# A change to a kernel

A Trainium2 kernel in raw Bass. Each change is traced through the code before it is run; then its result is given, and at the end why.

## The inputs

From the reference program:

~~~python
D_MODEL = 1024
BATCH = 1
SEQ = 1024
DEPTH = 1
CHUNK = 64
N_META = 16
HEAD_DIM = 64
SB_HEADS = 8
SWA_HEADS = 8
SWA_KV_HEADS = 2
SWA_GROUP = SWA_HEADS // SWA_KV_HEADS
SB_WIDTH = SB_HEADS * HEAD_DIM
SWA_WIDTH = SWA_HEADS * HEAD_DIM
SWA_KV_WIDTH = SWA_KV_HEADS * HEAD_DIM
MIX_WIDTH = SB_WIDTH + SWA_WIDTH
IN_WIDTH = 3 * SB_WIDTH + SWA_WIDTH + 2 * SWA_KV_WIDTH
IN_SPLITS = (SB_WIDTH, 2 * SB_WIDTH, 3 * SB_WIDTH, 3 * SB_WIDTH + SWA_WIDTH,
             3 * SB_WIDTH + SWA_WIDTH + SWA_KV_WIDTH)
SB_BLOCK = 128
WINDOW = 128
WINDOW_CHUNKS = WINDOW // CHUNK
ROPE_THETA = 10000.0
PEER_HEADS = 8
PEER_N_KEYS = 128
PEER_N_EXPERTS = PEER_N_KEYS * PEER_N_KEYS
PEER_KEY_DIM = 128
PEER_HALF = PEER_KEY_DIM // 2
PEER_TOPK = 16
PEER_TOKEN_BLOCK = 128
RMS_EPS = 1e-6
kernel_name = 'hybrid_stickbreak_swa_sink_peer_block'
_drawn_inputs = setup_inputs
def setup_inputs(seed: int = 0) -> dict:
    key = jax.random.key(seed)
    ks = jax.random.split(key, 16)
    f32 = jnp.float32
    nrm = lambda k, shape, s: jax.random.normal(k, shape, f32) * s
    return {
        'x': nrm(ks[0], (BATCH, SEQ, D_MODEL), 1.0),
        'meta_tokens': nrm(ks[1], (N_META, D_MODEL), 1.0),
        'ln_mix': 1.0 + nrm(ks[2], (DEPTH, D_MODEL), 0.02),
        'w_in': nrm(ks[3], (DEPTH, D_MODEL, IN_WIDTH), D_MODEL ** -0.5),
        'sb_out_norm': 1.0 + nrm(ks[4], (DEPTH, SB_WIDTH), 0.02),
        'swa_out_norm': 1.0 + nrm(ks[5], (DEPTH, SWA_WIDTH), 0.02),
        'sinks': nrm(ks[6], (DEPTH, SWA_HEADS), 0.5),
        'w_out': nrm(ks[7], (DEPTH, MIX_WIDTH, D_MODEL), MIX_WIDTH ** -0.5),
        'ln_ffn': 1.0 + nrm(ks[8], (DEPTH, D_MODEL), 0.02),
        'peer_query': nrm(ks[9], (DEPTH, D_MODEL, PEER_HEADS * PEER_KEY_DIM), D_MODEL ** -0.5),
        'peer_sub_keys': nrm(ks[10], (DEPTH, PEER_HEADS, 2, PEER_N_KEYS, PEER_HALF), PEER_HALF ** -0.5),
        'expert_u': nrm(ks[11], (DEPTH, PEER_N_EXPERTS, D_MODEL), D_MODEL ** -0.5),
        'expert_v': nrm(ks[12], (DEPTH, PEER_N_EXPERTS, D_MODEL), 0.1),
        'final_norm': 1.0 + nrm(ks[13], (D_MODEL,), 0.02),
    }
def setup_inputs(seed=0):
    import zlib
    import numpy as np
    out = dict(_drawn_inputs(seed))
    spreads = {}
    factors = {'sb_out_norm': 17.387,
     'swa_out_norm': 16.875,
     'sinks': 8.0,
     'ln_ffn': 30.244,
     'final_norm': 7.559}
    for name, (base, spread) in spreads.items():
        noise = np.random.default_rng([zlib.crc32(name.encode()), seed]).standard_normal(out[name].shape)
        drawn = base * np.exp(spread * noise) if base else spread * noise
        out[name] = __import__('jax').numpy.asarray(drawn.astype(out[name].dtype))
    for name, factor in factors.items():
        out[name] = (out[name] * factor).astype(out[name].dtype)
    return out
~~~

## The kernel

This version passes the check below. Parts that the changes do not touch are left out, as marked.

~~~python
from contextlib import ExitStack
import numpy as np
import concourse.bass as bass
from concourse import mybir
F32 = mybir.dt.float32
U32 = mybir.dt.uint32
ALU = mybir.AluOpType
ACT = mybir.ActivationFunctionType
AX = mybir.AxisListType
P = 128
D = 1024
SEQ = 1024
META = 16
HD = 64
HEADS = 8
PAIRS = HEADS // 2
DC = D // P
NT = SEQ // P
L = SEQ + META
QKW = 3 * P
VW = HEADS * HD + P
CHUNK = 64
WIN = META + 3 * CHUNK
PREV = META + CHUNK
KCOLS = META + CHUNK + SEQ
EPS = 1e-6
QSCALE = HD ** -0.5
NKEYS = 128
NEXP = NKEYS * NKEYS
TOPK = 16
PH = 8
K = PH * TOPK
NEG = -1e30
NB = 9
GRP = 2
NG = K // GRP
HALF = P // GRP
SEGS = []
# ... lines 39 to 43 left out
NC = _at
GW = 2 * P
def group_units(g, pairs):
    return [(i, j) for i in range(pairs) for j in list(range(2 * g + 1, -1, -1)) + [NT]]
def extent(g, j):
    return (P if j < NT else META), (P if j == 2 * g + 1 else 0), (P if 2 * g <= j < NT else 0)
FIRST_UNITS = [(p, j) for c in (0, 2) for j in (1, 0, NT) for p in (c, c + 1)]
FIRST_AT = 11
LATE = {0: (1, group_units(1, 4)), 1: (2, group_units(2, 2)), 3: (3, group_units(3, 2))}
LATE_OF = (0, 1, 1, 3, 3)
LATE_STEP = {0: (3, 2), 1: (2, 1), 3: (3, 2)}
LATE_AT = {f: [28 + LATE_STEP[f][0] * u // LATE_STEP[f][1] for u in range(len(units))]
           for f, (g, units) in LATE.items()}
LOGS, SOFT, LATER = 2, 4, 4
WEIGHTS = {f: LOGS + (step if each > 1 else 2 * step) for f, (step, each) in LATE_STEP.items()}
Z_BANKS = (2, 4, 5, 3)
ZB = len(Z_BANKS)
LKB = 6
def since(start, each, b, first):
    start += sum(each(LATE_OF[i]) for i in range(first))
    return each(first) * b + (start - each(first) * first)
def unit_base(b, first):
    return since(len(FIRST_UNITS), lambda f: len(LATE[f][1]), b, first)
def add_base(b, first):
    return since(sum(j < NT for _, j in FIRST_UNITS), lambda f: sum(j < NT for _, j in LATE[f][1]), b, first)
def out_base(b, first):
    return since(0, lambda f: LATE[f][1][-1][0] + 1, b, first)
def loads_of(f, m, units=None):
    return sum(1 + (j == NT) for _, j in LATE[f][1][m:units:LKB])
def late_units(first, group):
    return [u for u, at in enumerate(LATE_AT[first]) if at == group]
def last_of(first, i):
    return max(u for u, unit in enumerate(LATE[first][1]) if unit[0] == i)
KEY_PARTS = (((0, 2), (2, 6)), ((1, 3), (3, 7)))
QA, KA, QB, VA, KV = range(5)
UNIT_KINDS = [(m, p) for p in range(PAIRS) for m in (QA, KA, VA)] + [(KV, 0), (KV, 1)] + [(QB, p) for p in range(PAIRS)]
FRONT_KINDS = [(QB, p) for p in range(PAIRS)] + [(KV, 0)] + [(m, p) for p in range(PAIRS) for m in (QA, KA)]
CHUNKS = ([(m, p, 0, 1) for m, p in FRONT_KINDS] + [(m, p, 1, 2) for m, p in UNIT_KINDS]
          + [(m, p, 2, 4) for m, p in UNIT_KINDS])
NF = len(FRONT_KINDS)
NU = len(UNIT_KINDS)
PIECES = [(m, p, tb, c) for c, (m, p, t0, t1) in enumerate(CHUNKS) for tb in range(t0, t1)]
NP = len(PIECES)
NH = NF + 5
SPARE = NF + 11
STB = 4
STAGED = [i for i, (m, p, tb, c) in enumerate(PIECES) if m == QB or tb]
K_PIECE = {p: i for i, (m, p, tb, c) in enumerate(PIECES) if m == KA and tb == 0}
CHUNK_END = {c: i for i, (m, p, tb, c) in enumerate(PIECES)}
CHUNK_START = {c: i for i, (m, p, tb, c) in reversed(list(enumerate(PIECES)))}
CHUNK_HOME = [c if c < NF else NF + ((c - NF) % 2 if c < SPARE else 1) for c in range(len(CHUNKS))]
NEXT_CHUNK = {c: next((a for a in range(max(c + 1, NF), len(CHUNKS)) if CHUNK_HOME[a] == CHUNK_HOME[c]), None)
              for c in range(NF, len(CHUNKS))}
FRONT_AT = list(range(13)) + [14, 17, 20, 25, 26]
PIECE_AT = dict(zip(FRONT_AT, range(NH)))
NS = max(PIECE_AT) + 1
STREAM_GROUPS = ([1, 2, 4, 6, 7, 8, 9, 11, 13, 21, 23, 33, 35] + [NG + n for n in (0, 1, 4, 5, 9, 10, 17, 18, 21, 22, 25, 26, 33, 34, 43, 44, 53, 54)]
                 + [2 * NG + n for n in (0, 1, 4, 5, 9, 10, 17, 18, 21, 22, 25, 26, 33, 34, 43, 44, 51, 52)])
STREAM_AT = {n: NH + k for k, n in enumerate(STREAM_GROUPS)}
STREAM_BLOCKS = 3
SSQ_AT, KEYS_AT = (15, 12, 12), 29
def pieces_by(n):
    return NH + sum(at <= n for at in STREAM_GROUPS)
PIECE_BANK = [i % 2 for i in range(NF)] + [0, 1, 1, 0, 1] + [7] * (NP - NH)
PIECE_BEFORE = [max((j for j in range(i) if PIECE_BANK[j] == PIECE_BANK[i]), default=None) for i in range(NP)]
PARTS = [((0, 1), (1, 2), (2, 4), (4, 6), (6, 8))] + [((0, 4), (4, 8))] * (NT - 1)
def part_number(t, i):
    return sum(len(parts) for parts in PARTS[:t]) + i + 1
ONE_MORE, NARROW, WIDE = 42, 56, STREAM_BLOCKS * NG
RING = [8, 7, 0, 4, 5, 6, 2, 3]
# ... lines 114 to 124 left out
VISIT = [SLOT[:G + 1].count(slot) for G, slot in enumerate(SLOT)]
TILES = [0, 1, NT] + list(range(2, NT))
C_ID, C_TRI, C_ONES, C_M01, C_MNEG, C_PERM = (P * i for i in range(6))
C_IOTA = 6 * P
C_WM = C_IOTA + NC
C_GAIN = C_WM + 2 * WIN
C_LNM = C_GAIN + 8
C_ID64 = C_LNM + DC
C_ALL = C_ID64 + HALF
class Own:
    def __init__(self, engine, semaphore):
        self.engine, self.semaphore, self.n = engine, semaphore, 0
    def link(self, instruction):
        self.n += 1
        instruction.then_inc(self.semaphore, 1)
        self.engine.wait_ge(self.semaphore, self.n)
    def settle(self):
        if self.n:
            self.engine.wait_ge(self.semaphore, self.n)
            self.engine.sem_clear(self.semaphore)
            self.n = 0
def block_program(nc, x, meta, w_chunks, w_v, consts, rope_cs, w_out, sinks, ln_ffn, fnorm,
                  w_query, keys_t, experts, out):
    with ExitStack() as ctx:
        def sb(name, words):
            return ctx.enter_context(nc.sbuf_tensor(name, [P, words], F32))
        def sem(name):
            return ctx.enter_context(nc.semaphore(name))
        def scratch(name, shape):
            return nc.dram_tensor(name, shape, F32, kind="Internal").ap()
        def parts(region, sizes):
            at, views = 0, []
            for words in sizes:
                views.append(region[:, at:at + words])
                at += words
            return views
        def grid(view, a):
            return view.rearrange("p (a n) -> p a n", a=a)
        ps = ctx.enter_context(nc.psum_tensor("ps", [P, 8, 512], F32))
# ... lines 164 to 212 left out
        TOP_AT = 2 * 2048 + 4 * D + 512 + P + 512
# ... lines 214 to 217 left out
        hnT = grid(sq_v, DC)
        half = TOPK // 2 * NC
        eq_pT, eq_ssb = (
            grid(view[:, 0:2 * step], 2)[:, :, 0:half].rearrange("p u (k n) -> p u k n", n=NC)
            for view, step in ((pT_v, PH * NKEYS), (ssb_v, half)))
        qT = grid(qT_v, PH)
        ob = grid(qT_v[:, 0:512], 4)
# ... lines 225 to 248 left out
        q_first, (k_first_v,) = grid(hnn, PAIRS), parts(r_wk[:, TOP_AT:], [PAIRS * (GW + META)])
        k_first = grid(k_first_v, PAIRS)
        stage = [fnb[:, GW * u:GW * u + GW] for u in range(STB)]
        kb_first = r_wk[:, TOP_AT + 2 * 256 + 2 * PH * NC + 512 + 2 * K:TOP_AT + 2 * 256 + 2 * PH * NC + 512 + 4 * K]
        def chunk_home(c):
            return wchunk[CHUNK_HOME[c]]
        def chunk_loads(c):
            return sum(CHUNK_HOME[a] == CHUNK_HOME[c] for a in range(c + 1))
        def piece_sums(i, w=GW):
            return ps[:, PIECE_BANK[i], 0:w]
        def pT_of(t):
            return (grid(hnn, 8), sq) if t else (pT[:, 0, :, :], pT[:, 1, :, :])
# ... lines 261 to 268 left out
        newton = small[:, 60:64]
        qb_dram = scratch("qb_dram", [P, NT, PAIRS, P])
        kb_dram = scratch("kb_dram", [P, SEQ])
        vb_dram = scratch("vb_dram", [SEQ, P])
        oa_dram = scratch("oa_dram", [P, NT, PAIRS, P])
        xs_dram = scratch("xs_dram", [P, 4 * D])
        lq_dram = scratch("lq_dram", [P, PAIRS, SEQ])
        lkv_dram = scratch("lkv_dram", [P, PAIRS, NT, 2 * P])
        lkm_dram = scratch("lkm_dram", [P, PAIRS, META])
        lvm_dram = scratch("lvm_dram", [META, PAIRS, P])
        consts_in, side_in, wv_in = sem("consts_in"), sem("side_in"), sem("wv_in")
# ... lines 280 to 283 left out
        v_summed, v_kept, zeroed = sem("v_summed"), sem("v_kept"), sem("zeroed")
        side_out, v_out, kf_out = sem("side_out"), sem("v_out"), sem("kf_out")
        chunk_in = [sem(f"chunk_in{i}") for i in range(NF + 2)]
        stage_out = [sem(f"stage_out{i}") for i in range(STB)]
        proj_summed, proj_kept, turn_done, rope_done = (
            sem("proj_summed"), sem("proj_kept"), sem("turn_done"), sem("rope_done"))
        oa_first, fo_out = sem("oa_first"), sem("fo_out")
        kb_out, idx_half = sem("kb_out"), sem("idx_half")
        ob_kept, ob_summed, ob_scaled, ob_added = sem("ob_kept"), sem("ob_summed"), sem("ob_scaled"), sem("ob_added")
        q0_kept, key0_done, key0_kept = sem("q0_kept"), sem("key0_done"), sem("key0_kept")
# ... lines 294 to 301 left out
        tile_in, score_done, max_ready, exp_ready, p_ready = (
            sem("tile_in"), sem("score_done"), sem("max_ready"), sem("exp_ready"), sem("p_ready"))
# ... lines 304 to 324 left out
        def gate(eng, name, semaphore, value):
            eng.wait_ge(semaphore, value)
            eng.sem_inc(passed[name], 1)
        N_SIDE = 3
        block = ctx.enter_context(nc.Block())
        @block.sync
        def _(sp_eng):
            e = sp_eng
            def load_x(n):
                rows = x[n * P:n * P + P, :] if n < NT else meta
                e.dma_start(xt_of[n][0:rows.shape[0], :], rows).then_inc(x_in[n], 16)
            def load_chunk(c):
                m, p, t0, t1 = CHUNKS[c]
                e.dma_start(chunk_home(c), w_chunks[PAIRS * m + p]).then_inc(chunk_in[CHUNK_HOME[c]], 16)
            rope_of = rope_cs.rearrange("p (a n) -> p a n", a=2)
# ... lines 340 to 344 left out
            for c in range(1, 7):
                load_chunk(c)
                load_x(c + 1)
                if c == 4:
                    e.dma_start(cs_of[:, :, :], rope_of[:, :, 0:WIN]).then_inc(tile_in, 16)
            load_chunk(7)
            e.dma_start(sinkb[:, :], sinks.partition_broadcast(P)).then_inc(side_in, 16)
            load_chunk(8)
            e.dma_start(wv[:, :, :], w_v).then_inc(wv_in, 16)
            for c in range(9, NF + 2):
                load_chunk(c)
            e.dma_start(keysT[:, :, :], keys_t).then_inc(side_in, 16)
            e.dma_start(lnb[:, :], ln_ffn.partition_broadcast(P)).then_inc(side_in, 16)
            e.dma_start(hs[:, :], x[0:P, :]).then_inc(hs_in, 16)
            e.sem_inc(h2_free, 1)
            def store_piece(i):
                m, p, tb, c = PIECES[i]
                t0 = GW * tb
                e.wait_ge(proj_kept, i + 1)
                if m == KA and tb == 0:
                    e.dma_start(lkv_dram[:, p, 0:2, 0:P], grid(k_first[:, p, 0:GW], 2)).then_inc(kf_out, 16)
                    e.dma_start(lkm_dram[:, p, :], k_first[:, p, GW:GW + META]).then_inc(kf_out, 16)
                elif m == KV and tb == 0:
                    e.dma_start(kb_dram[:, 0:GW], kb_first).then_inc(kb_out, 16)
                elif m != QA or tb:
                    s = STAGED.index(i)
                    of, out_ = stage[s % STB], stage_out[s % STB]
                    if m == KV and p == 0:
                        e.dma_start(kb_dram[:, t0:t0 + GW], of).then_inc(out_, 16)
                    elif m == KV:
                        e.dma_start(vb_dram[t0:t0 + GW, :].rearrange("(n p) c -> p n c", p=P), grid(of, 2)).then_inc(out_, 16)
                    elif m == QB and tb == 0:
                        e.dma_start(qb_dram[:, 1, p, :], of[:, 0:P]).then_inc(out_, 16)
                    elif m == QB:
                        e.dma_start(qb_dram[:, 2 * tb:2 * tb + 2, p, :], grid(of, 2)).then_inc(out_, 16)
                    elif m == QA:
                        e.dma_start(lq_dram[:, p, t0:t0 + GW], of).then_inc(out_, 16)
                    else:
                        half = P * (m == VA)
                        e.dma_start(lkv_dram[:, p, 2 * tb:2 * tb + 2, half:half + P], grid(of, 2)).then_inc(out_, 16)
            def stored(n):
                for m in range(STB):
                    e.wait_ge(stage_out[m], 16 * sum(i < n for i in STAGED[m::STB]))
            def load_window(t):
                t0 = P * t - CHUNK
                e.dma_start(qb_v, qb_dram[:, t, :, :].rearrange("p i n -> p (i n)")).then_inc(tile_in, 16)
                e.dma_start(kbcur[:, META:WIN], kb_dram[:, t0:t0 + 3 * CHUNK]).then_inc(tile_in, 16)
                e.dma_start(cs_of[:, :, META:WIN], rope_of[:, :, META + P * t:WIN + P * t]).then_inc(tile_in, 16)
                e.dma_start(vprev[META:PREV, :], vb_dram[t0:t0 + CHUNK, :]).then_inc(tile_in, 16)
                e.dma_start(vown[:, :], vb_dram[P * t:P * t + P, :]).then_inc(tile_in, 16)
            def load_first_half(t):
                e.dma_start(oa_v, oa_dram[:, t, :, :].rearrange("p i n -> p (i n)")).then_inc(oa_in, 16)
            def load_rows(t):
                e.dma_start(hs[:, :], x[bass.ds(t * P, P), :]).then_inc(hs_in, 16)
            for s in range(NS + 1):
                if s - 1 in PIECE_AT:
                    i = PIECE_AT[s - 1]
                    c = PIECES[i][3]
                    if c in NEXT_CHUNK:
                        e.wait_ge(proj_summed, i + 1)
                        load_chunk(NEXT_CHUNK[c])
                    store_piece(i)
                if s == 9:
                    e.wait_ge(xT_ready, len(TILES))
                    e.dma_start(xs_dram, r_uv[:, 4 * D:8 * D]).then_inc(xs_out, 16)
                    e.wait_ge(proj_summed, 8)
                    for c in (4, 5, 6, 7, 0, 1, 2, 3):
                        e.dma_start(wout[:, c, :], w_out[:, c, :]).then_inc(wout_in, 16)
                if s == 13:
                    e.wait_ge(v_kept, 3)
                    for p in range(PAIRS):
                        e.dma_start(lkv_dram[:, p, 0:2, P:2 * P], vall[:, 0:2, P * p:P * p + P]).then_inc(v_out, 16)
                    e.dma_start(lvm_dram[:, :, :].rearrange("m i n -> m (i n)"), vall[0:META, 2, 0:512]).then_inc(v_out, 16)
                    e.dma_start(vb_dram[0:P, :], vown[:, :]).then_inc(side_out, 16)
                    e.dma_start(vb_dram[P:2 * P, :], vall[:, 1, 512:VW]).then_inc(side_out, 16)
                    e.wait_ge(v_summed, 3)
                    e.wait_ge(proj_summed, 11)
# ... lines 422 to 427 left out
                if s == 21:
                    gate(e, "sp", mix_done, 4)
                    stored(NF)
                    e.wait_ge(side_out, 16 * 2)
                    e.wait_ge(kb_out, 16)
                    load_window(1)
                    e.wait_ge(fo_out, 16 * PAIRS)
                    load_first_half(1)
            def piece_moves(n0, n1):
                for n in STREAM_GROUPS:
                    if n0 <= n < n1:
                        i = STREAM_AT[n]
                        c = PIECES[i][3]
                        if CHUNK_END[c] == i and NEXT_CHUNK[c] is not None:
                            gate(e, "sp", proj_summed, i + 1)
                            load_chunk(NEXT_CHUNK[c])
                        store_piece(i)
            def load_group(first, u):
                return 28 if u < LKB else LATE_AT[first][u - LKB] + WEIGHTS[first] + 1
            def late_moves(b, first):
                g, units = LATE[first]
                ub, ob_ = unit_base(b, first), out_base(b, first)
                pairs = units[-1][0] + 1
                def pair_of(i):
                    return bass.ds(2 * (b - first) + i, 1) if first else slice(i, i + 1)
                def load_queries(i):
                    e.dma_start(lq[:, i % 2:i % 2 + 1, :], lq_dram[:, pair_of(i), GW * g:GW * g + GW]
                                ).then_inc(lq_in[i % 2], 16)
                def store_out(i):
                    gate(e, "sp", lo_ready, ob_ + i + 1)
                    p = 2 * (b - first) + i if first else i
                    e.dma_start(oa_dram[:, 2 * g:2 * g + 2, p, :], grid(lo[:, i % 2, :], 2)).then_inc(lo_out[i % 2], 16)
                gate(e, "sp", mix_done, 4 * b + 8)
                if b < STREAM_BLOCKS:
                    stored(pieces_by(NG * b + (11 if b else 16)))
                load_queries(0)
                if pairs > 2:
                    load_queries(1)
                at = NG * b + (11 if b else 16)
                for u, (i, j) in enumerate(units):
                    m = u % LKB
                    if u >= 2:
                        piece_moves(at, NG * b + load_group(first, u))
                        at = NG * b + load_group(first, u)
                    if u == 2:
                        if pairs == 2:
                            if b < STREAM_BLOCKS:
                                stored(pieces_by(at))
                            load_queries(1)
                        gate(e, "sp", qT_done, PH * b + 2 * PH)
                    if u >= LKB:
                        gate(e, "sp", lw_used, ub + u - LKB + 1)
                    if j < NT:
                        e.dma_start(grid(lkv[m], 1), lkv_dram[:, pair_of(i), j:j + 1, :].rearrange("p o j c -> p (o j) c")
                                    ).then_inc(lkv_in[m], 16)
                    else:
                        e.dma_start(grid(lkv[m][:, 0:META], 1), lkm_dram[:, pair_of(i), :]).then_inc(lkv_in[m], 16)
                        e.dma_start(grid(lkv[m][0:META, P:2 * P], 1), lvm_dram[:, pair_of(i), :]
                                    ).then_inc(lkv_in[m], 16)
                    for p in range(pairs):
                        if u == last_of(first, p) + LKB:
                            if p + 2 < pairs:
                                load_queries(p + 2)
                            store_out(p)
                if b == 0:
                    gate(e, "sp", rows_used, NB + max(G for G in range(K) if SLOT[G] in (2, 3)) + 1)
                    e.dma_start(r_uv[:, 4 * D:8 * D], xs_dram).then_inc(xs_in, 16)
                piece_moves(at, NG * b + NG)
                if b == STREAM_BLOCKS - 1:
                    stored(NP)
                    e.dma_start(fnb[:, :], fnorm.partition_broadcast(P)).then_inc(fnb_in, 16)
                gate(e, "sp", lw_used, ub + len(units))
                load_window(b + 2)
                for p in range(pairs):
                    if last_of(first, p) + LKB >= len(units):
                        store_out(p)
                gate(e, "sp", lo_out[0], 8 * (ob_ + pairs))
                gate(e, "sp", lo_out[1], 8 * (ob_ + pairs))
                load_first_half(b + 2)
            def store_block(b):
                e.wait_ge(out_ready, b + 1)
                e.dma_start(out[P * b:P * b + P, :], h2cur[:, :]).then_inc(out_done, 16)
            for b in range(NT):
                if 0 < b < STREAM_BLOCKS:
                    e.wait_ge(h3_ready, b + 1)
                    e.dma_start(hnn[:, :], fnorm.partition_broadcast(P)).then_inc(gain_in, 16)
                    piece_moves(NG * b, NG * b + 2)
                if b:
# ... lines 516 to 537 left out
        def _(pool):
# ... lines 539 to 541 left out
            def add_to(acc, sp, c0, own):
                if own:
                    i = g.tensor_copy(acc[:, :, c0:c0 + P], sp[:, :, c0:c0 + P])
                if c0 + own < GW:
                    i = g.tensor_tensor(acc[:, :, c0 + own:GW], acc[:, :, c0 + own:GW], sp[:, :, c0 + own:GW], ALU.add)
                return i
# ... lines 548 to 552 left out
            def late_add(b, first, u):
                g_, units = LATE[first]
                i, j = units[u]
                if j < NT:
                    r, c0, own = extent(g_, j)
                    gate(pool, "pool", ltri_done, unit_base(b, first) + u + 1)
                    add_to(lacc, lsp3[u % 3], c0, own).then_inc(lacc_ready, 1)
# ... lines 560 to 562 left out
            gate(pool, "pool", v_summed, 3)
            gate(pool, "pool", proj_summed, NF)
            gate(pool, "pool", lw_used, len(FIRST_UNITS))
            def add_group(b, late, u):
                at = NG * b + LATE_AT[late][u] + LATER + 4
                return LATE_AT[late][u] + LATER + (3 if NARROW <= at < WIDE else 4)
            def gathers_of(b, late=None):
                for k in range(K):
# ... lines 571 to 575 left out
                    G = K * b + k
                    if BEFORE[G] is not None:
                        gate(pool, "pool", rows_used, NB + BEFORE[G] + 1)
                    elif SLOT[G] == 1:
                        gate(pool, "pool", proj_summed, NF + NU)
                    elif G < K:
                        if SLOT[G] == 2:
# ... lines 583 to 595 left out
        def _(act):
# ... lines 597 to 600 left out
            def log_exp_table():
                act.sem_inc(passed["act"], 1)
                a.preload_act_table_set("natural_log_exp_and_others")
            def rsqrt_of(r, sums, n):
                link(a.activation(r, sums, ACT.Ln, scale=1.0 / n, bias=epscol[0:r.shape[0], :]))
                return a.activation(r, r, ACT.Exp, scale=-0.5)
            def rsqrt_mean(r, sums, n):
                log_exp_table()
                return rsqrt_of(r, sums, n)
            act.wait_ge(eps_set, 1)
            log_exp_table()
            def square_rows(k):
                n = TILES[k]
                rows = P if n < NT else META
                act.wait_ge(x_in[n], 16)
                link(a.activation(pT_v[0:rows, D * (k % 2):D * (k % 2) + D], xt_of[n][0:rows, :], ACT.Square,
                                  accum_out=nssq[0:rows, k:k + 1]))
                rsqrt_of(nr[0:rows, k:k + 1], nssq[0:rows, k:k + 1], D).then_inc(squared, 1)
            def keep_values(k):
                n, rows = ((0, P), (1, P), (2, META))[k]
                act.wait_ge(v_summed, k + 1)
                if k == 2:
                    far, cut = ps[HALF:HALF + META, 6, :], VW // 2
                    a.activation(vall[0:META, 2, 0:cut], ps[0:META, 7, 0:cut], ACT.Copy)
                    a.activation(vall[0:META, 2, cut:512], far[:, 0:512 - cut], ACT.Copy)
                    act.wait_ge(zeroed, 2)
                    a.activation(vprev[0:META, :], far[:, 512 - cut:VW - cut], ACT.Copy).then_inc(v_kept, 1)
                else:
                    a.activation(vall[0:rows, n, 0:512], ps[0:rows, 7, :], ACT.Copy)
                    own_values = (vown[:, :], vall[:, 1, 512:VW])[k]
                    a.activation(own_values, ps[0:rows, 6, 0:P], ACT.Copy).then_inc(v_kept, 1)
            for k in range(5):
                square_rows(k)
            def keep_piece(i):
                m, p, tb, c = PIECES[i]
                scale = QSCALE if m in (QA, QB) else 1.0
                w = GW + META if m == KA and tb == 0 else GW
                sums = piece_sums(i, w)
                if tb == 0 and m in (QA, KA):
                    into = (q_first if m == QA else k_first)[:, p, :]
                elif tb == 0 and m == KV:
                    into = kb_first
                else:
                    s = STAGED.index(i)
                    into = stage[s % STB]
                    if s >= STB:
                        gate(act, "act", stage_out[s % STB], 16 * (s // STB))
                act.wait_ge(proj_summed, i + 1)
                if m == QB and tb == 0:
                    a.activation(qb[:, p, :], sums[:, 0:P], ACT.Copy, scale=scale)
                    into, sums = into[:, 0:P], sums[:, P:GW]
                if m == KV and tb == 0:
                    a.activation(kbcur[:, META + CHUNK:WIN], sums[:, 0:P], ACT.Copy)
                    a.activation(kbcur[:, 0:META], piece_sums(i, GW + META)[:, GW:GW + META], ACT.Copy)
                a.activation(into, sums, ACT.Copy, scale=scale).then_inc(proj_kept, 1)
            def unit_logs(u, az, z):
                link(a.activation(az, z, ACT.Abs))
                link(a.activation(az, az, ACT.Exp, scale=-1.0))
                a.activation(az, az, ACT.Ln, bias=1.0).then_inc(llog_ready, 1)
            def bank(u, r, c0):
                return grid(ps[0:r, Z_BANKS[u % ZB], :], 2)[:, :, c0:GW]
            def first_logs(u):
                p, j = FIRST_UNITS[u]
                r, c0, own_ = extent(0, j)
                if u >= 2:
                    gate(act, "act", lsp_ready, u - 1)
                act.wait_ge(lz_ready, u + 1)
                unit_logs(u, grid(faz[0:r, u % 2, :], 2)[:, :, c0:GW], bank(u, r, c0))
            def first_weights(u):
                p, j = FIRST_UNITS[u]
                r, c0, own_ = extent(0, j)
                if u >= 2:
                    gate(act, "act", lw_used, u - 1)
                act.wait_ge(ltri_done, u + 1)
                a.activation(grid(fw[0:r, u % 2, :], 2)[:, :, c0:GW], bank(u, r, c0), ACT.Exp).then_inc(lw_ready, 1)
            def late_logs(b, first, u):
                ub = unit_base(b, first)
                r, c0, own_ = extent(LATE[first][0], LATE[first][1][u][1])
                if u >= 3:
                    gate(act, "act", ltri_done, ub + u - 2)
                    gate(act, "act", lacc_ready, add_base(b, first) + sum(x < NT for _, x in LATE[first][1][:u - 2]))
                act.wait_ge(lz_ready, ub + u + 1)
                unit_logs(u, lsp3[u % 3][0:r, :, c0:GW], bank(u, r, c0))
            def late_weights(b, first, u):
                ub = unit_base(b, first)
                r, c0, own_ = extent(LATE[first][0], LATE[first][1][u][1])
                if u >= 2:
                    gate(act, "act", lw_used, ub + u - 1)
                act.wait_ge(ltri_done, ub + u + 1)
                a.activation(lw[u % 2][0:r, :, c0:GW], bank(u, r, c0), ACT.Exp).then_inc(lw_ready, 1)
# ... lines 691 to 795 left out
            def finish(b):
                if b == NT - 1:
                    log_exp_table()
                act.wait_ge(h3_ready, b + 2)
                link(a.activation(qT_v[:, :], h2cur[:, :], ACT.Square, accum_out=r4[:, 0:1]))
                if b < NT - 1:
                    log_exp_table()
                rsqrt_of(r4[:, 1:2], r4[:, 0:1], D).then_inc(h3_squared, 1)
            def experts_of(b, more, late=None):
                for n in range(NG):
# ... lines 806 to 817 left out
                    if n in (own_at if b else own_first):
                        tile_step((own_at if b else own_first)[n], b)
                    if late is not None and (late_units(late, n - WEIGHTS[late]) or late_units(late, n - LOGS)):
                        log_exp_table()
                        for u in late_units(late, n - WEIGHTS[late]):
# ... lines 823 to 830 left out
        def _(dve):
# ... lines 832 to 838 left out
            def polish(r, sums, n):
                rows, w = r.shape
                m, q = (newton[0:rows, w * i:w * i + w] for i in range(2))
                v.tensor_scalar(m, sums, 1.0 / n, EPS, ALU.mult, ALU.add)
                link(v.tensor_tensor(q, r, r, ALU.mult))
                link(v.tensor_tensor(q, q, m, ALU.mult))
                link(v.tensor_scalar(q, q, -0.5, 1.5, ALU.mult, ALU.add))
                link(v.tensor_tensor(r, r, q, ALU.mult))
            def norm_rows(k):
                n = TILES[k]
                rows = P if n < NT else META
                dve.wait_ge(squared, k + 1)
                polish(nr[0:rows, k:k + 1], nssq[0:rows, k:k + 1], D)
                v.tensor_scalar(xt_of[n][0:rows, :], xt_of[n][0:rows, :], nr[0:rows, k:k + 1], None, ALU.mult
                                ).then_inc(scaled, 1)
            def keep_turned(k):
                n = TILES[k]
                rows = P if n < NT else META
                if n < 2 or n == NT:
                    at = P * n if n < NT else GW
                    into = xn0[:, :, at:at + rows]
# ... lines 860 to 876 left out
            def softplus(u, sp, az, z, c0, own_):
                i = v.scalar_tensor_tensor(out=sp[:, :, c0:GW], in0=z, scalar=0.0, in1=az, op0=ALU.max, op1=ALU.add)
                if own_:
                    link(i)
                    i = v.tensor_tensor(sp[:, :, c0:c0 + P], sp[:, :, c0:c0 + P],
                                        mask01.unsqueeze(1).to_broadcast([P, 2, P]), ALU.mult)
                i.then_inc(lsp_ready, 1)
            def bank(u, r, c0):
                return grid(ps[0:r, Z_BANKS[u % ZB], :], 2)[:, :, c0:GW]
            def first_softplus(u):
                p, j = FIRST_UNITS[u]
                r, c0, own_ = extent(0, j)
                if u >= 2:
                    gate(dve, "dve", ltri_done, u - 1)
                    gate(dve, "dve", lacc_ready, sum(x < NT for _, x in FIRST_UNITS[:u - 1]))
                dve.wait_ge(llog_ready, u + 1)
                softplus(u, lsp[0:r, u % 2, :, :], grid(faz[0:r, u % 2, :], 2)[:, :, c0:GW], bank(u, r, c0), c0, own_)
            def first_out(p):
                base = GW * (p % 2)
                v.tensor_copy(oa[:, p, :], ps[:, 7, base:base + P])
                v.tensor_copy(fo[:, p, :], ps[:, 7, base + P:base + GW]).then_inc(oa_first, 1)
            def late_softplus(b, first, u):
                g, units = LATE[first]
                r, c0, own_ = extent(g, units[u][1])
                sp = lsp3[u % 3][0:r, :, :]
                dve.wait_ge(llog_ready, unit_base(b, first) + u + 1)
                softplus(u, sp, sp[:, :, c0:GW], bank(u, r, c0), c0, own_)
            def late_out(b, first, i):
                if i >= 2:
                    dve.wait_ge(lo_out[i % 2], 8 * (out_base(b, first) + i - i % 2))
                dve.wait_ge(lw_used, unit_base(b, first) + last_of(first, i) + 1)
                v.tensor_copy(lo[:, i % 2, :], ps[:, 6, GW * (i % 2):GW * (i % 2) + GW]).then_inc(lo_ready, 1)
            def spread(into, of, n0, n1):
                for q in range(GRP):
                    for j in range(GRP):
                        last = v.tensor_copy(
                            into[HALF * q:HALF * q + HALF, n0:n1].rearrange("p (m j) -> p m j", j=GRP)[:, :, j],
                            of[HALF * j:HALF * j + HALF, n0:n1].rearrange("p (m q) -> p m q", q=GRP)[:, :, q])
                return last
            def repeat_rows():
                for q in range(GRP):
                    for j in range(GRP):
                        last = v.tensor_copy(hnrep[HALF * q:HALF * q + HALF, j, :], hnn[HALF * j:HALF * j + HALF, :])
                link(last)
            def top8(values, places, scores, rows):
                for row in rows:
                    last = v.max(values[:, row, 0:8], scores[:, row, :])
                link(last)
                for row in rows:
                    last = v.max_index(places[:, row, 0:8], values[:, row, 0:8], scores[:, row, :])
                link(last)
            def next8(values, places, scores, rows):
                for row in rows:
                    last = v.match_replace(scores[:, row, :], values[:, row, 0:8], scores[:, row, :], -3e38)
                link(last)
                for row in rows:
                    last = v.max(values[:, row, 8:16], scores[:, row, :])
                link(last)
                for row in rows:
                    last = v.max_index(places[:, row, 8:16], values[:, row, 8:16], scores[:, row, :])
                link(last)
            def top16(values, places, scores, rows):
                top8(values, places, scores, rows)
                next8(values, places, scores, rows)
            def look_up(h, half0, halves, eq):
                cols = slice(TOPK // 2 * half0, TOPK // 2 * (half0 + halves))
                link(v.tensor_copy(posf[:, h, cols], pos[:, h, cols]))
                every = [P, halves, TOPK // 2, NC]
                eq = eq[:, 0:halves]
                link(v.tensor_tensor(eq, iota.unsqueeze(1).unsqueeze(1).to_broadcast(every),
                                     grid(posf[:, h, cols], halves).unsqueeze(3).to_broadcast(every), ALU.is_equal))
                link(v.tensor_tensor(eq, eq, ci[:, h, :].unsqueeze(1).unsqueeze(1).to_broadcast(every), ALU.mult))
                link(v.tensor_reduce(grid(idxf3[:, h, cols], halves), eq, AX.X, ALU.add))
            dve.wait_ge(side_in, 16 * N_SIDE)
            def tile_step(step, t):
# ... lines 952 to 964 left out
                elif step == "mask":
                    dve.wait_ge(score_done, t + 1)
                    if t >= 2 and t - 2 < len(LATE_OF):
                        first = LATE_OF[t - 2]
                        stored = out_base(t - 2, first) + LATE[first][1][-1][0] + 1
                        dve.wait_ge(lo_out[0], 8 * stored)
                        dve.wait_ge(lo_out[1], 8 * stored)
                    m = winmask[:, 0 if t == 0 else 1, :]
                    for i in range(4):
# ... lines 974 to 1062 left out
                elif step[0] == "top":
                    if t == 0 and step[1] == 0:
                        gate(dve, "dve", key0_kept, 1)
                    elif step[1] % 4 == 0 or (t, step[1]) == (0, 1):
                        gate(dve, "dve", key_kept, 4 * t + 2 + 2 * (step[1] // 4))
                    top16(topv, topi, s_all, (step[1], PH + step[1]))
# ... lines 1069 to 1101 left out
            for s in range(max(at0) + 1):
# ... lines 1103 to 1110 left out
                if s in at0:
                    if at0[s] == ("top", 0):
                        dve.wait_ge(kf_out, 16 * 2 * PAIRS)
                        dve.wait_ge(kb_out, 16)
                    if at0[s] == "repeat":
                        dve.wait_ge(proj_summed, NF)
                        dve.wait_ge(hn_ready, 2)
                        repeat_rows()
                    else:
                        tile_step(at0[s], 0)
            def add_rows(b):
                dve.wait_ge(rows_used, K * b + K + NB)
                hg = h2cur[:, :].rearrange("p (a n) -> p a n", a=2)
                v.tensor_tensor(hg, ps[:, 0:2, :], hg, ALU.add).then_inc(h3_ready, 1)
            def finish(b):
                dve.wait_ge(h3_squared, b + 1)
                polish(r4[:, 1:2], r4[:, 0:1], D)
                if b + 1 < STREAM_BLOCKS:
                    dve.wait_ge(gain_in, 16 * b + 16)
                    gain = hnn
# ... lines 1131 to 1137 left out
            def gated_ident(m):
                b, n = m // NG, m % NG
                for i, (h0, h1) in enumerate(PARTS[b]):
                    if n == TOPK // GRP * h0:
                        dve.wait_ge(routed, part_number(b, i))
                if m >= 3:
                    dve.wait_ge(diag_ready, GRP * (m - 2))
                v.tensor_tensor(gid[m % 3][:, :, :], ident64.unsqueeze(1).to_broadcast([P, GRP, HALF]),
                                gates[b % 2][:, GRP * n:GRP * n + GRP].unsqueeze(2).to_broadcast([P, GRP, HALF]),
                                ALU.mult).then_inc(gid_ready, 1)
            def experts_of(b, more, late=None):
# ... lines 1149 to 1151 left out
                else:
                    gated_ident(0)
                later_gain = 0 < b < STREAM_BLOCKS
                for n in range(NG + 1):
                    if n < NG:
# ... lines 1157 to 1188 left out
        def _(pe):
# ... lines 1190 to 1192 left out
            def idle_products(n):
                for _ in range(n):
                    t_.matmul(ps[:, 7, 0:P], ident, ident, start=True, stop=True)
            def turn_rows(k):
                n = TILES[k]
                rows = P if n < NT else META
                if k >= 2:
                    pe.wait_ge(xT_ready, k - 1)
                pe.wait_ge(scaled, k + 1)
                for c in range(DC):
                    last = t_.transpose(ps[:, 2 + 2 * (k % 2) + c // 4, P * (c % 4):P * (c % 4) + rows],
                                        xt_of[n][0:rows, P * c:P * c + P], ident[0:rows, 0:rows])
                last.then_inc(turned, 1)
# ... lines 1206 to 1223 left out
            def sum_piece(i):
                m, p, tb, c = PIECES[i]
                if CHUNK_START[c] == i:
                    gate(pe, "pe", chunk_in[CHUNK_HOME[c]], 16 * chunk_loads(c))
                if i in (0, 4, NF):
                    gate(pe, "pe", xT_ready, {0: 2, 4: 3, NF: 5}[i])
                if i == NF + NU:
                    gate(pe, "pe", xs_in, 16)
                if i == NF + 1:
                    gate(pe, "pe", ob_added, 1)
                if i == NF + 3:
                    gate(pe, "pe", ob_added, 2)
                if i == NF + 4:
                    gate(pe, "pe", key0_kept, 1)
                if PIECE_BEFORE[i] is not None:
                    gate(pe, "pe", proj_kept, PIECE_BEFORE[i] + 1)
                if i >= NH:
                    at = STREAM_GROUPS[i - NH]
                    after = STREAM_GROUPS[i - NH - 1] if i > NH else -1
                    if i == NH:
                        gate(pe, "pe", key_kept, 4)
                    for b in range(STREAM_BLOCKS):
                        if after <= NG * b + SSQ_AT[b] < at:
                            gate(pe, "pe", h2_ready, b + 2)
                        if after <= NG * b + KEYS_AT < at:
                            gate(pe, "pe", key_kept, 4 * b + 8)
                w = chunk_home(c)
                if m == VA or (m, p) == (KV, 1):
                    for u in range(2):
                        for c in range(DC):
                            last = t_.matmul(piece_sums(i)[:, P * u:P * u + P], xnT[:, tb - 1, c, P * u:P * u + P],
                                             w[:, c, :], start=c == 0, stop=c == DC - 1)
                else:
                    width = GW + META if tb == 0 and m in (KA, KV) else GW
                    for c in range(DC):
                        tokens = xnT[:, tb - 1, c, :] if tb else xn0[:, c, 0:width]
                        last = t_.matmul(piece_sums(i, width), w[:, c, :], tokens, start=c == 0, stop=c == DC - 1)
                last.then_inc(proj_summed, 1)
            def bank(u, r, c0, c1=GW):
                return grid(ps[0:r, Z_BANKS[u % ZB], :], 2)[:, :, c0:c1]
            def unit_scores(u, h, r, c0, k, q):
                rows = slice(HD * h, HD * h + HD)
                t_.matmul(bank(u, r, c0)[:, h, :], k[rows, 0:r], q[rows, c0:GW], start=h == 0, stop=False,
                          skip_group_check=True).then_inc((lz_half, lz_ready)[h], 1)
            def unit_later(u, r, c0, own, sp, acc):
                rest = c0 + own
                last = t_.matmul(bank(u, r, c0), negtri[0:r, 0:r], sp[0:r, :, c0:GW], start=False,
                                 stop=not own and rest == GW, skip_group_check=True)
                if own:
                    last = t_.matmul(bank(u, r, c0, rest), ident, maskneg.unsqueeze(1).to_broadcast([P, 2, P]),
                                     start=False, stop=rest == GW, skip_group_check=True)
                if rest < GW:
                    last = t_.matmul(bank(u, r, rest), negones[:, 0:r], acc[:, :, rest:GW], start=False, stop=True,
                                     skip_group_check=True)
                last.then_inc(ltri_done, 1)
            def unit_weigh(out, c0, r, values, w, start, stop):
                for h in range(2):
                    last = t_.matmul(out[HD * h:HD * h + HD, c0:GW], values[0:r, HD * h:HD * h + HD], w[0:r, h, c0:GW],
                                     start=start, stop=stop, skip_group_check=True)
                last.then_inc(lw_used, 1)
            def first_scores(u, h):
                p, j = FIRST_UNITS[u]
                r, c0, own = extent(0, j)
                if h == 0:
                    gate(pe, "pe", proj_kept, K_PIECE[p] + 1)
                    if u >= ZB:
                        gate(pe, "pe", lw_ready, u - ZB + 1)
# ... lines 1291 to 1297 left out
            def first_later(u):
                p, j = FIRST_UNITS[u]
                r, c0, own = extent(0, j)
                gate(pe, "pe", lsp_ready, u + 1)
                if c0 + own < GW:
                    gate(pe, "pe", lacc_ready, sum(x < NT for _, x in FIRST_UNITS[:u - 1]))
                unit_later(u, r, c0, own, lsp[:, u % 2, :, :], facc[:, p % 2, :, :])
            def first_weigh(u):
                p, j = FIRST_UNITS[u]
                r, c0, own = extent(0, j)
                if u == len(FIRST_UNITS) // 2:
                    gate(pe, "pe", oa_first, 2)
                gate(pe, "pe", lw_ready, u + 1)
                if u == 0:
                    gate(pe, "pe", v_kept, 3)
                unit_weigh(ps[:, 7, GW * (p % 2):GW * (p % 2) + GW], c0, r, vall[:, min(j, 2), P * p:P * p + P],
                           grid(fw[:, u % 2, :], 2), j == 1 and p % 2 == 0, j == NT)
# ... lines 1315 to 1335 left out
            def late_later(b, first, u):
                g, units = LATE[first]
                i, j = units[u]
                r, c0, own = extent(g, j)
                gate(pe, "pe", lsp_ready, unit_base(b, first) + u + 1)
                if c0 + own < GW:
                    gate(pe, "pe", lacc_ready, add_base(b, first) + sum(x < NT for _, x in units[:u]))
                unit_later(u, r, c0, own, lsp3[u % 3], lacc)
            def late_weigh(b, first, u):
                g, units = LATE[first]
                i, j = units[u]
                r, c0, own = extent(g, j)
                if i and units[u - 1][0] != i:
                    gate(pe, "pe", lo_ready, out_base(b, first) + i)
                gate(pe, "pe", lw_ready, unit_base(b, first) + u + 1)
                unit_weigh(ps[:, 6, GW * (i % 2):GW * (i % 2) + GW], c0, r, lkv[u % LKB][:, P:2 * P], lw[u % 2],
                           j == 2 * g + 1, j == NT)
            def tile_step(step, t):
                if step == "turn":
                    k0 = META if t else 0
                    if t == 0:
                        pe.wait_ge(zeroed, 2)
                        pe.wait_ge(proj_kept, 1 + PAIRS)
                    elif t == 1:
                        pe.wait_ge(key_kept, 4)
# ... lines 1361 to 1398 left out
                elif step == "ob_sum":
                    pe.wait_ge(ob_kept, 1)
                    pe.wait_ge(proj_kept, 12)
                    for i in range(4):
                        last = t_.matmul(ps[:, 1, 0:1], sq[:, 4 + i, :], onecol, start=i == 0, stop=i == 3)
# ... lines 1404 to 1412 left out
                elif step[0] == "mix":
# ... lines 1414 to 1424 left out
                    if t == 0 and i == 3:
                        pe.wait_ge(proj_kept, NF + 1)
                        into = 0
                    for c in range(c0, c1):
# ... lines 1429 to 1454 left out
                elif step == "key0":
                    pe.wait_ge(q0_kept, 1)
                    pe.wait_ge(proj_kept, NF + 3)
                    for i in range(2):
                        rows = slice(HD * i, HD * i + HD)
# ... lines 1460 to 1562 left out
def rope_table():
    f = np.float32
    half = HD // 2
    freq = f(10000.0) ** (-np.arange(half, dtype=f) / f(half))
    position = np.concatenate([np.arange(META), np.zeros(CHUNK), np.arange(META, L)]).astype(f)
    angle = (position[None, :] * np.tile(freq, P // half)[:, None]).astype(f)
    sign = np.where(np.arange(P) % HD < half, f(-1), f(1))[:, None]
    return np.concatenate([np.cos(angle), sign * np.sin(angle)], axis=1).astype(f)
def kernel(x, meta_tokens, ln_mix, w_in, sb_out_norm, swa_out_norm, sinks, w_out, ln_ffn, peer_query,
# ... lines 1572 to 1574 left out
    def rows(w):
        return w.reshape(-1, P, w.shape[-1]).transpose(1, 0, 2)
    w_in, w_out = np.asarray(w_in)[0], np.asarray(w_out)[0]
    width = HEADS * HD
    order = np.arange(width).reshape(2, PAIRS, HD).transpose(1, 0, 2).reshape(-1)
# ... lines 1580 to 1598 left out
    for name, array in given:
        arrays["in_" + name] = np.ascontiguousarray(array)
        args.append(nc.dram_tensor("in_" + name, array.shape, F32, kind="ExternalInput").ap())
    out = nc.dram_tensor("result", (SEQ, D), F32, kind="ExternalOutput").ap()
# ... lines 1603 to 1606 left out
~~~

## The check

Each version is built for the chip and then run in the instruction-level simulator with its race detector on. The run must end, and the outputs must be finite and agree with the reference within bounds. A version can fail by a data race, a semaphore race, a deadlock, NaN or inf, wrong values, a read of memory that it has not written, or a refusal by the build. The simulator fills memory that was never written with NaN and refuses most reads of bytes that still belong to an earlier tile.

## Change 1, to the kernel above

~~~diff
--- before.py
+++ after.py
@@ -357,7 +357,7 @@
             e.dma_start(lnb[:, :], ln_ffn.partition_broadcast(P)).then_inc(side_in, 16)
             e.dma_start(hs[:, :], x[0:P, :]).then_inc(hs_in, 16)
             e.sem_inc(h2_free, 1)
-            def store_piece(i):
+            def store_front(i):
                 m, p, tb, c = PIECES[i]
                 t0 = GW * tb
                 e.wait_ge(proj_kept, i + 1)
@@ -403,7 +403,8 @@
                     if c in NEXT_CHUNK:
                         e.wait_ge(proj_summed, i + 1)
                         load_chunk(NEXT_CHUNK[c])
-                    store_piece(i)
+                    if i < NF:
+                        store_front(i)
                 if s == 9:
                     e.wait_ge(xT_ready, len(TILES))
                     e.dma_start(xs_dram, r_uv[:, 4 * D:8 * D]).then_inc(xs_out, 16)
@@ -441,7 +442,6 @@
                         if CHUNK_END[c] == i and NEXT_CHUNK[c] is not None:
                             gate(e, "sp", proj_summed, i + 1)
                             load_chunk(NEXT_CHUNK[c])
-                        store_piece(i)
             def load_group(first, u):
                 return 28 if u < LKB else LATE_AT[first][u - LKB] + WEIGHTS[first] + 1
             def late_moves(b, first):
@@ -631,6 +631,31 @@
                     a.activation(own_values, ps[0:rows, 6, 0:P], ACT.Copy).then_inc(v_kept, 1)
             for k in range(5):
                 square_rows(k)
+            def store_piece(i):
+                m, p, tb, c = PIECES[i]
+                t0 = GW * tb
+                act.wait_ge(proj_kept, i + 1)
+                if m == KA and tb == 0:
+                    a.dma_start(lkv_dram[:, p, 0:2, 0:P], grid(k_first[:, p, 0:GW], 2)).then_inc(kf_out, 16)
+                    a.dma_start(lkm_dram[:, p, :], k_first[:, p, GW:GW + META]).then_inc(kf_out, 16)
+                elif m == KV and tb == 0:
+                    a.dma_start(kb_dram[:, 0:GW], kb_first).then_inc(kb_out, 16)
+                elif m != QA or tb:
+                    s = STAGED.index(i)
+                    of, out_ = stage[s % STB], stage_out[s % STB]
+                    if m == KV and p == 0:
+                        a.dma_start(kb_dram[:, t0:t0 + GW], of).then_inc(out_, 16)
+                    elif m == KV:
+                        a.dma_start(vb_dram[t0:t0 + GW, :].rearrange("(n p) c -> p n c", p=P), grid(of, 2)).then_inc(out_, 16)
+                    elif m == QB and tb == 0:
+                        a.dma_start(qb_dram[:, 1, p, :], of[:, 0:P]).then_inc(out_, 16)
+                    elif m == QB:
+                        a.dma_start(qb_dram[:, 2 * tb:2 * tb + 2, p, :], grid(of, 2)).then_inc(out_, 16)
+                    elif m == QA:
+                        a.dma_start(lq_dram[:, p, t0:t0 + GW], of).then_inc(out_, 16)
+                    else:
+                        half = P * (m == VA)
+                        a.dma_start(lkv_dram[:, p, 2 * tb:2 * tb + 2, half:half + P], grid(of, 2)).then_inc(out_, 16)
             def keep_piece(i):
                 m, p, tb, c = PIECES[i]
                 scale = QSCALE if m in (QA, QB) else 1.0
@@ -653,6 +678,8 @@
                     a.activation(kbcur[:, META + CHUNK:WIN], sums[:, 0:P], ACT.Copy)
                     a.activation(kbcur[:, 0:META], piece_sums(i, GW + META)[:, GW:GW + META], ACT.Copy)
                 a.activation(into, sums, ACT.Copy, scale=scale).then_inc(proj_kept, 1)
+                if i >= NF:
+                    store_piece(i)
             def unit_logs(u, az, z):
                 link(a.activation(az, z, ACT.Abs))
                 link(a.activation(az, az, ACT.Exp, scale=-1.0))
~~~

### Trace

1. Hunks in order.
 - Hunk 1: on SP, `store_piece` becomes `store_front`, with the same body.
 - Hunk 2: the SP front loop over `PIECE_AT` stores only `i < NF`. The chunk reloads stay.
 - Hunk 3: `piece_moves` on SP loses `store_piece(i)`, including its `wait_ge(proj_kept, i + 1)`.
 - Hunk 4: a copy of `store_piece` is defined on Act, with `a.dma_start`. It touches `stage` (inside `fnb`), `stage_out[0..3]`, `kb_dram`, `vb_dram`, `qb_dram`, `lq_dram`, `lkv_dram`, `kf_out`, `kb_out`.
 - Hunk 5: `keep_piece` on Act calls `store_piece(i)` when `i >= NF`.

2. Numbers. `FRONT_KINDS` has 4 + 1 + 8 entries, so NF = 13 and NH = 18. `UNIT_KINDS` has 12 + 2 + 4 = 18, so NU = 18. The tb = 1 pieces are i = 13..30: i = 13..24 are QA, KA, VA of the four pairs, 25 and 26 are KV, and 27..30 are QB for p = 0..3. The tb = 2 and 3 pieces follow from 31. `STAGED` is 0, 1, 2, 3, then 13, 14 and on, so s = i - 9 from i = 13.

3. Are the front stores still complete? i = 0..3 (QB) go to stages 0..3, i = 4 (KV) goes to `kb_first`, and 5..12 are QA and KA of tb 0. All are below 13, so `kf_out` still gets 8 increments of 16 and `kb_out` gets 16, all from SP. The KA and KV tb 0 branches on Act are never taken. No counter is short.

4. Can the mixed issuers upset `stage_out`? Piece 13 has s = 4, slot 0, and Act first passes `gate(act, "act", stage_out[s % STB], 16 * (s // STB))` with value 16, which SP's store of piece 0 supplies. The next DMA on that semaphore is issued only after that wait. At s = 22, slot 2, the gate asks 80, the full count of s = 2, 6, 10, 14, 18. Two DMAs on one slot's semaphore are therefore never in flight together, and each value has one meaning.

5. Does the DMA on Act read finished SBUF bytes? `a.activation(into, ...).then_inc(proj_kept, 1)` is followed by `act.wait_ge(proj_kept, i + 1)`, which pieces kept in order meet. The DMA is a plain copy between SBUF and DRAM issued from ACT, which the Trainium skill (DMA page) lists as an HWDGE issuer. The overwrite of the slot is held by the gate of step 4. The names `lkv_dram`, `stage` and `k_first` are in the enclosing scope. The stage accesses are ordered.

6. Can SP now hang in `stored`? For b = 0, `stored(pieces_by(16))`: the stream groups up to 16 are 1, 2, 4, 6, 7, 8, 9, 11, 13, nine of them, so n = 27. Act issues these stores right after keeping each piece, and the chunk loads remain on SP ahead of this wait wherever the printed lines show them. Act's own wait needs only its own activation. No new cycle appears in the printed lines.

7. DRAM readers come next, since the writes have left the SP queue. `lkv_dram` and `lq_dram` in block 0, g = 1: the late units read tb 0 and tb 1 data of all four pairs, pieces 13..24. `stored(27)` covers i < 27 with full counts on all four slots. These reads are ordered by semaphore, independent of the queue.

8. `load_window(2)`, issued at the end of `late_moves(0, 0)`, reads `kb_dram[:, 192:384]` and `vb_dram[192:384]`. The tb 1 part comes from pieces 25 and 26, both below 27 and covered. It also reads `qb_dram[:, 2, :, :]`. That slice is written by `a.dma_start(qb_dram[:, 2 * tb:2 * tb + 2, p, :], ...)` with tb = 1, pieces 27, 28, 29, 30. Their groups are `STREAM_GROUPS` entries 21, 23, 33, 35. Which wait shows these four landed before the read?

9. Candidate waits on SP.
 - `stored(pieces_by(16))` stops at 27.
 - At u == 2, the extra `stored` needs `pairs == 2`; in block 0 pairs = 4.
 - `stored(NP)` runs only at b = STREAM_BLOCKS - 1 = 2.
 - `gate(e, "sp", proj_summed, i + 1)` in `piece_moves` concerns PE sums, not DRAM.
 - `gate(e, "sp", lw_used, ub + len(units))` follows from Act's exponentials, at most an issue-side fact about its DMAs.
 
 No earlier hidden SP line can have waited for pieces 29 and 30: from chunk 24 on all chunks use home NF + 1, so chunk 29 is loaded after piece 28 is summed and chunk 30 after piece 29, both inside this `late_moves` call.

10. Could Act's slot gate carry the order? Piece 27 is s = 18, slot 2, next demanded by piece 31 at group 64. Piece 30 is s = 21, slot 1, next demanded by piece 34, group NG + 5 = 69. The last late unit of block 0, u = 19, is formed at `LATE_AT` = 28 + 57 // 2 = 56, and its weights at 56 + 7 = 63. SP's read is released by `lw_used` of that unit, so neither demand lies before it. Nothing printed waits for completion of stores 27..30 before `load_window(2)`.

11. What held it before? Writes and read both sat on SP's queue in program order. The Trainium skill (DMA page) says that one queue alone gives no completion order, so this was thin, yet the earlier version passes the check. Now writer and reader are on the ACT and SP queues, two different ones, where the same page gives the completion semaphore as the only ordering. Even the queue order is gone.

12. Remaining windows. `load_window(3)` reads `qb_dram[:, 3]`, also pieces 27..30, but `stored(pieces_by(NG + 11))` in `late_moves(1, ...)` precedes it. `load_window(4)` follows `stored(NP)`, and so does the `fnb` reload. `load_window(1)` follows `stored(NF)`, over SP-written pieces. These close.

13. Weighing: counts, slots and operands stand, and no hang shows. One fault remains: Act's DMA writes of `qb_dram[:, 2:4, p, :]` and SP's DMA read of `qb_dram[:, 2]` have no completion wait between them. Values may well come out right on simulated timing, since 28 groups separate them, but the race detector should report unordered DRAM accesses. The forecast is a data race on `qb_dram`.

Verdict before the run: it fails with a data race (chance of passing: 12 in 100).

### Result

The version failed with a data race.

~~~text
RaceCondition: Single-core race (core 0)
READ(qb_dram) without proper synchronization with prior op WRITE(qb_dram) that updates stage_out2 to 80, but this READ only waited on stage_out2 >= 64. Both are SDMA packets (numbered per (queue, engine) ring, over the whole run, in the order their producers registered them): prior is packets on HWDGE queue of Activation (qActDynamicHW) engines 0,1,2,3,4,5,6,7,8,9,10,11,12,13,14,15 (#14 on engine 0); current is packets on HWDGE queue of SP (qSPDynamicHW) engines 0,1,2,3,4,5,6,7,8,9,10,11,12,13,14,15 (#127 on engine 0): different DMA queues, and nothing but a waited semaphore orders packets acr [cut]
Prior Instruction I-6670 : ACT DMACopy wait:S[proj_kept]>=28 out=[dt.float32@qb_dram_set+1024:[[4096, 128], [512, 2], [1, 128]]] in=[dt.float32@fnb_set+512:[[1024, 128], [128, 2], [1, 128]]] queue=qActDynamicHW mode=Copy oob_is_err=True cce_op=AluOpType.bypass single_packet=False ant_dge_precooked=True  update:S[stage_out2]+=16
Current Instruction I-285 :  SP DMACopy out=[dt.float32@r_wk_set+8192:[[12320, 128], [1, 512]]] in=[dt.float32@qb_dram_set+1024:[[4096, 128], [1, 512]]] queue=qSPDynamicHW mode=Copy oob_is_err=True cce_op=AluOpType.bypass single_packet=False ant_dge_precooked=True  update:S[tile_in]+=16
~~~

## Trying a fix

Steps 8 to 10 found this fault. I-6670 is piece 27's store, raising `stage_out2` to 80; I-285 is `load_window(2)`'s `qb_dram` read, which waited only for 64. The message is cut after "packets acr". SP needs full counts for pieces 27 to 30 before that window.

~~~diff
--- before.py
+++ after.py
@@ -494,4 +494,6 @@
                     e.dma_start(r_uv[:, 4 * D:8 * D], xs_dram).then_inc(xs_in, 16)
                 piece_moves(at, NG * b + NG)
+                if b == 0:
+                    stored(NF + NU)
                 if b == STREAM_BLOCKS - 1:
                     stored(NP)
~~~

`stored(NF + NU)` covers pieces below 31, so slot 2 is awaited at 80 and the other slots include pieces 28 to 30. Their chunk loads precede the wait, and piece 31 is kept in block 1, so no cycle shows. Later windows already follow wider waits. Act's next store on a slot is gated by the counted value. The risk is a hidden overlay that leaned on SP's removed `proj_kept` waits; a pass is likelier. Chance of passing: 80 in 100.

The patched version passed the check.

The run confirms that awaiting pieces 27 to 30 before `load_window(2)` is enough for the check; the patched version was not run on a chip. This cures the fault: the two lines add a real completion wait, in block 0 alone, and the stores stay on Act. SP gives up running ahead of those four stores there. The wait could also stand directly before `load_window(b + 2)`. That a hidden overlay might lean on the removed waits was a guess at left-out lines; no such fault appeared.

## Why change 1 failed

The deciding rule is in the message, "different DMA queues, and nothing but a waited semaphore", and in the Trainium skill's DMA page. Before the change, the stores from `piece_moves` and the window's read were in SP's own queue, and the check passed. A read after an earlier write is not ordered within one ring either, so the shared queue alone did not order them. What did is inferred: by that page an increment lands only after every earlier write of its DMA engine, SP issued `lkv` loads behind those stores, and a wait on their `lkv_in` ahead of `lw_used` would cover the stores. That wait would be in left-out lines. From Act's queue the stores need not come before those loads. A chip has the same hazard; whether it would read stale data there was not run.

The trace in hindsight. Steps 8 to 10 decided it, naming the `qb_dram` pieces 27 to 30 and the read in `load_window(2)`. Step 10 is false in "its weights at 56 + 7 = 63": `WEIGHTS[0]` is 2 + 3 = 5, so 61. Step 13 is false in "28 groups separate them": from group 35 to 61 is 26, and piece 27 of the message, at group 21, is 40 away. The finding stands, since 61 is still below 64 and 69. Step 7 is false in giving pieces 13 to 24 as the source of the tb 0 data too: the stores of tb 0 keys and values are counted by `kf_out` and `v_out`, which `stored` does not await, and they stay on SP. Step 11 names program order on SP's queue as what held the earlier version; that order alone does not put a read after an earlier write. The result settles step 9: no hidden line supplied the wait. Step 6's absence of a hang rested partly on left-out lines; the patched version ran to its end.

To carry over. When DMA stores move to another issuing engine, list each later access to those DRAM bytes and check that a wait, direct or through other engines, covers the completion of every store into them that it must follow. A wait for a later DMA on the old queue may have covered the stores before, and it need not cover them from the new queue.
